# A change to a kernel

A Trainium2 kernel in Tile. Each change is traced through the code before it is run; then its result is given, and at the end why.

## The inputs

From the reference program:

~~~python
D_MODEL = 1024
BATCH = 1
SEQ = 2048
DEPTH = 1
GRID_W = 64
MEM_TOKENS = 256
MLSTM_HEADS = 4
MLSTM_QK_DIM = 64
MLSTM_V_DIM = 128
MLSTM_CHUNK = 64
MLSTM_CONV = 5
NA_HEADS = 8
NA_HEAD_DIM = 32
NA_WIN_ROWS = 8
NA_WIN_COLS = 16
MEM_HEADS = 4
MEM_HEAD_DIM = 64
N_BRANCH = 3
D_FF = 4 * D_MODEL
EPS = 1e-6
MLSTM_QK_W = MLSTM_HEADS * MLSTM_QK_DIM
MLSTM_V_W = MLSTM_HEADS * MLSTM_V_DIM
NA_W = NA_HEADS * NA_HEAD_DIM
MEM_W = MEM_HEADS * MEM_HEAD_DIM
IN_SPLITS = (2 * MLSTM_QK_W, MLSTM_V_W, MLSTM_V_W, 2 * MLSTM_HEADS, 2 * MLSTM_HEADS,
             3 * NA_W, MEM_W, N_BRANCH * D_MODEL)
D_IN = sum(IN_SPLITS)
kernel_name = 'hybrid_mlstm_natten_memxattn_block'
_drawn_inputs = setup_inputs
def setup_inputs(seed: int = 0) -> dict:
    key = jax.random.key(seed)
    ks = jax.random.split(key, 24)
    nrm = lambda k, shape, scale: jax.random.normal(k, shape, jnp.float32) * scale
    gain = lambda k, shape: 1.0 + 0.1 * jax.random.normal(k, shape, jnp.float32)
    L = DEPTH
    f_bias = (jnp.linspace(3.0, 6.0, MLSTM_HEADS, dtype=jnp.float32)[None, None, :]
              + nrm(ks[8], (L, 2, MLSTM_HEADS), 0.1))
    return {
        'x': nrm(ks[0], (BATCH, SEQ, D_MODEL), 1.0),
        'mem': nrm(ks[1], (BATCH, MEM_TOKENS, D_MODEL), 1.0),
        'g_mix': gain(ks[2], (L, D_MODEL)),
        'w_in': nrm(ks[3], (L, D_MODEL, D_IN), D_MODEL ** -0.5),
        'conv_w': nrm(ks[4], (L, MLSTM_CONV, 2 * MLSTM_QK_W), MLSTM_CONV ** -0.5),
        'conv_b': nrm(ks[5], (L, 2 * MLSTM_QK_W), 0.02),
        'b_igate': nrm(ks[6], (L, 2, MLSTM_HEADS), 0.1),
        'b_fgate': f_bias,
        'g_mlstm': gain(ks[7], (L, MLSTM_V_W)),
        'w_proj_mlstm': nrm(ks[9], (L, MLSTM_V_W, D_MODEL), MLSTM_V_W ** -0.5),
        'g_na_q': gain(ks[10], (L, NA_HEAD_DIM)),
        'g_na_k': gain(ks[11], (L, NA_HEAD_DIM)),
        'rpb': nrm(ks[12], (L, NA_HEADS, 2 * NA_WIN_ROWS - 1, 2 * NA_WIN_COLS - 1), 0.1),
        'w_proj_na': nrm(ks[13], (L, NA_W, D_MODEL), NA_W ** -0.5),
        'g_mem': gain(ks[14], (L, D_MODEL)),
        'w_mem_kv': nrm(ks[15], (L, D_MODEL, 2 * MEM_W), D_MODEL ** -0.5),
        'g_mem_q': gain(ks[16], (L, MEM_HEAD_DIM)),
        'g_mem_k': gain(ks[17], (L, MEM_HEAD_DIM)),
        'w_proj_mem': nrm(ks[18], (L, MEM_W, D_MODEL), MEM_W ** -0.5),
        'w_out': nrm(ks[19], (L, D_MODEL, D_MODEL), D_MODEL ** -0.5),
        'g_ffn': gain(ks[20], (L, D_MODEL)),
        'w_up': nrm(ks[21], (L, D_MODEL, D_FF), D_MODEL ** -0.5),
        'w_down': nrm(ks[22], (L, D_FF, D_MODEL), D_FF ** -0.5),
    }
def setup_inputs(seed=0):
    import zlib
    import numpy as np
    out = dict(_drawn_inputs(seed))
    spreads = {}
    factors = {'conv_b': 32.004,
     'b_igate': 64.0,
     'g_na_q': 6.629,
     'g_na_k': 6.582,
     'rpb': 28.737,
     'g_mem': 6.754,
     'g_mem_q': 8.0,
     'g_mem_k': 8.0,
     'g_mlstm': 7.255}
    for name, (base, spread) in spreads.items():
        noise = np.random.default_rng([zlib.crc32(name.encode()), seed]).standard_normal(out[name].shape)
        drawn = base * np.exp(spread * noise) if base else spread * noise
        out[name] = __import__('jax').numpy.asarray(drawn.astype(out[name].dtype))
    for name, factor in factors.items():
        out[name] = (out[name] * factor).astype(out[name].dtype)
    return out
~~~

## The kernel

This version passes the check below. Parts that the changes do not touch are left out, as marked.

~~~python
import numpy as np
import concourse.bass as bass
from concourse import mybir
F32 = mybir.dt.float32
F32R = mybir.dt.float32r
BF16 = mybir.dt.bfloat16
AF = mybir.ActivationFunctionType
ALU = mybir.AluOpType
AX = mybir.AxisListType
PSUM = bass.MemoryType.PSUM
DRAM = bass.MemoryType.DRAM
D = 1024
S = 2048
TB = 512
LOW = 200
LATER = 60
TICKS_2, START_2 = 4, 20
EV = {1: 2, 2: 2, 3: 9}
XT = 2
POOL_W = 4
LATER_3 = 6
STORE = 'sync'
ORDER_0 = (2, 3, 0, 1)
WSP, WRAW, AHEAD = 5, 3, 5
NB = S // TB
EPS = 1e-6
NEG = -1e30
FF = 4096
ROWS, GW = 32, 64
GATES_1 = [2, 3]
GATES_2 = [1, 0]
SPILL = [0, 1]
NA_RATE = {0: 1, 1: 1, 2: 1, 3: 2}
def units(g):
    def navm(w):
        return [(np.concatenate([w[q:q + 256, 2064:2576], w[q:q + 256, 1536:1552]], axis=1)
                 .reshape(2, 128, 528).transpose(1, 0, 2), 2) for q in range(0, 1024, 256)]
    def ch(w):
        return [(w[:, c:c + 128].reshape(8, 128, 128).transpose(1, 0, 2), 8) for c in range(0, w.shape[1], 128)]
    def tok(w):
        return [(w[q:q + 256, c:c + 512].reshape(2, 128, 512).transpose(1, 0, 2), 2)
                for c in range(0, w.shape[1], 512) for q in range(0, w.shape[0], 256)]
# ... lines 43 to 51 left out
def unit_index():
    shapes = dict(w_in=(D, 5648), w_mem_kv=(D, 512), w_proj_mlstm=(512, D), w_proj_na=(256, D),
                  w_proj_mem=(256, D), w_out=(D, D), w_up=(D, FF), w_down=(FF, D))
    out, n = {}, 0
    for name, us in units({k: np.zeros(v, np.int8) for k, v in shapes.items()}).items():
        out[name] = [(n + i, nk) for i, (_, nk) in enumerate(us)]
        n += len(us)
    return out
class Body:
    def __init__(self, tc, a):
        self.tc, self.nc, self.a = tc, tc.nc, a
        self.n = self.nw = 0
        self.streams, self.qkq, self.memq, self.aux_end = [], [], [], False
        self.na_ready, self.na_end, self.na_rate, self.tk = [], False, 1, 0
        self.jobs = []
        self.wplan, self.wready = self.plan(), []
    def t(self, tag, shape, bufs, dt=F32):
        self.n += 1
        return self.p_a.tile(list(shape), dt, name=f"{tag}_{self.n}", tag=tag, bufs=bufs)
    def ev(self):
        return self.t("ev", [128, 512], self.ev_bufs)
    def store(self, dst, src):
        getattr(self.nc, STORE).dma_start(dst, src)
    def ps(self, tag, shape=(128, 512)):
        self.n += 1
        return self.p_ps.tile(list(shape), F32, name=f"{tag}_{self.n}", tag=tag, padded_shape=[128, 512] if len(shape) == 2 else None)
    def tick(self):
        f = self.jobs.pop(0) if self.jobs else None
        if f:
            f()
        for g in list(self.streams):
            try:
                next(g)
            except StopIteration:
                self.streams.remove(g)
        self.tk = (self.tk + 1) % 4
    def drain(self):
        while self.streams:
            self.tick()
    def unit_stream(self, q, lanes):
        live = [None] * len(lanes)
        while q or any(live) or not self.aux_end:
            for i, ticks in enumerate(lanes):
                if self.tk not in ticks:
                    continue
                while live[i] or q:
# ... lines 98 to 101 left out
                    except StopIteration:
                        live[i] = None
            yield
    def plan(self):
        u = unit_index()
        out = list(u["w_mem_kv"])
        for b in range(NB):
            for n in ("naqk", "qk", "navm", "v"):
                out += u[n]
            if b in GATES_1:
                out += u["gate"]
            out += u["o"]
        for g in GATES_2:
            out += u["gate"]
        return out + (2 * (u["proj"] + u["w_out"]) + u["mlp"]) * (NB // 2)
    def fetch(self):
# ... lines 118 to 120 left out
        raw = self.p_w.tile([128, 1056], F32, name=f"wr_{self.n}", tag="wraw", bufs=WRAW)
        w = self.p_w.tile([128, 2, 1056], F32R, name=f"ws_{self.n}", tag="wsp", bufs=WSP)
# ... lines 123 to 125 left out
        nc.sync.dma_start(raw, self.a["w_units"][i] if i < first else self.a["w_navm"][i - first])
        prio = self.tc.cur_priority
        self.tc.cur_priority = prio + LATER
        nc.scalar.activation(w[:, 0], raw, AF.Copy)
        self.nw += 1
        eng = nc.gpsimd if self.nw % POOL_W == 0 else nc.vector
        eng.tensor_tensor(w[:, 1], raw, w[:, 0].bitcast(F32), ALU.subtract)
        self.tc.cur_priority -= LATER
        self.wready.append(w.rearrange("p l (k c) -> p l k c", k=nk))
    def take(self, n=4):
        while len(self.wready) < n + AHEAD and self.wplan:
            self.fetch()
        w, self.wready = self.wready[:n], self.wready[n:]
        return w
    def mm3(self, out, lhs, rhs, first, last):
        mm = self.nc.tensor.matmul
        mm(out, lhs[0], rhs[0], start=first, stop=False)
        mm(out, lhs[0], rhs[1], start=False, stop=False)
        mm(out, lhs[1], rhs[0], start=False, stop=last)
    def run(self):
        tc = self.tc
        with tc.tile_pool(name="c", bufs=1) as self.p_c, \
             tc.tile_pool(name="dr", bufs=1, space=DRAM) as self.p_d, \
             tc.tile_pool(name="w", bufs=1) as self.p_w:
            with tc.manual_schedule(engines={mybir.EngineType.PE}):
                self.phases()
    def psum(self, fn, **bufs):
        with self.tc.tile_pool(name="ps" + fn.__name__, bufs=1, space=PSUM) as pool:
            self.p_ps = PsPool(pool, bufs)
            fn()
    def phases(self):
# ... lines 157 to 159 left out
        with tc.tile_pool(name="h", bufs=1) as self.p_h:
            with tc.tile_pool(name="x", bufs=1) as self.p_x, \
                 tc.tile_pool(name="p1", bufs=1) as self.p_a:
                self.ev_bufs = EV[1]
                self.psum(self.phase_1, mm=2, tr=3, mx=3)
            with tc.tile_pool(name="p2", bufs=1) as self.p_a:
                self.ev_bufs = EV[2]
                self.psum(self.phase_2, mm=2, pn=2, mx=4)
            with tc.tile_pool(name="p3", bufs=1) as self.p_a:
                self.ev_bufs = EV[3]
                self.psum(self.phase_3, mm=5, tr=3)
        self.debug()
    def debug(self):
        for k, ap in self.a.items():
            if k.startswith("dbg_"):
                src = self.scr[k[4:]]
                if isinstance(src, list):
                    for i, s in enumerate(src):
                        self.nc.sync.dma_start(ap[i], s)
                else:
                    self.nc.sync.dma_start(ap, src)
    def consts(self):
        nc, a = self.nc, self.a
        ct = lambda name, shape, dt=F32: self.p_c.tile(shape, dt, name=name)
        self.ident = ct("ident", [128, 128])
        nc.vector.memset(self.ident, 0.0)
        nc.gpsimd.affine_select(out=self.ident, in_=self.ident, compare_op=ALU.not_equal, fill=1.0,
                                base=0, pattern=[[-1, 128]], channel_multiplier=1)
        self.mhalf = ct("mhalf", [128, 16])
        nc.vector.memset(self.mhalf, -0.5)
        self.gbc = ct("gbc", [128, D])
    def scratch(self):
        d = lambda name, shape, dt=F32: self.p_d.tile(shape, dt, name=name)
        self.scr = dict(
            qk=d("s_qk", [128, 4, S]),
            v=[d(f"s_v{b}", [TB, 512]) for b in range(NB)],
            og=[d(f"s_o{b}", [TB, 512]) for b in range(NB)],
            gate=[d(f"s_g{b}", [24, 128, TB]) for b in range(NB)],
            qs=d("s_qs", [128, 8, 2, 2, 2, 128]),
            ks=d("s_ks", [128, 2, 2, S]),
            vna=d("s_vna", [2, ROWS, 40, 256]),
            hf=[d(f"s_hf{c}", [128, 512]) for c in range(S // 128)],
            hna=d("s_hna", [128, 2, 2, S]),
            hmem=d("s_hmem", [128, 2, 2, S]),
            ig=d("s_ig", [8, S]),
            fg=d("s_fg", [8, S]),
            lf=d("s_lf", [8, S]),
            w=[[d(f"s_w{i}{b}", [4, TB]) for b in range(NB)] for i in range(2)],
            hm=[d(f"s_hm{b}", [128, 2, 4, TB]) for b in range(NB)],
            hT={b: d(f"s_hT{b}", [128, 2, 8, TB]) for b in SPILL},
        )
    def rstd(self, ss, n, tag):
        nc = self.nc
        k = ss.shape[1]
        self.n += 1
        r = self.p_c.tile([128, k], F32, name=f"rs_{self.n}", tag="rs" + tag, bufs=4)
        nc.gpsimd.tensor_scalar(r, ss, 1.0 / n, EPS, ALU.mult, ALU.add)
        nc.gpsimd.tensor_tensor(r, r, self.mhalf[:, :k], ALU.pow)
        return r
    def small(self, k, tag):
        self.n += 1
        return self.p_c.tile([128, k], F32, name=f"sm_{self.n}", tag=f"sm{tag}{k}", bufs=12)
    def prep(self, xt, gbc, out, junk):
        nc = self.nc
        ss = self.small(1, "x")
        nc.scalar.activation(junk, xt, AF.Square, accum_out=ss)
        r = self.rstd(ss, D, "x")
        nc.vector.scalar_tensor_tensor(out, xt, r, gbc, ALU.mult, ALU.mult)
    def trans_part(self, xh, dst, t, g):
        nc = self.nc
        p = self.ps("tr", (128, 4, 128))
        for j in range(4):
            nc.tensor.transpose(p[:, j], xh[:, j * 128:(j + 1) * 128], self.ident)
        hi = dst[:, 0, 4 * g:4 * g + 4, t * 128:(t + 1) * 128]
        lo = dst[:, 1, 4 * g:4 * g + 4, t * 128:(t + 1) * 128]
        nc.scalar.activation(hi, p, AF.Copy)
        nc.vector.tensor_tensor(lo, p, hi.bitcast(F32), ALU.subtract)
    def trans(self, xh, dst, t, later=0):
        jobs = [lambda g=g: self.trans_part(xh[:, g * 512:g * 512 + 512], dst, t, g) for g in range(2)]
        if later:
            self.jobs += [None] * (later - len(self.jobs) - 1) + jobs
        else:
            for f in jobs:
                f()
    def load_norm(self, src, gbc, gsrc=None):
        self.n += 1
        xt = self.p_x.tile([128, D], F32, name=f"xt_{self.n}", tag="xt", bufs=XT)
        self.nc.sync.dma_start(xt, src)
        if gsrc:
            self.nc.sync.dma_start(gbc, gsrc)
        junk = self.p_x.tile([128, D], BF16, name=f"xq_{self.n}", tag="xq", bufs=1)
        self.prep(xt, gbc, xt, junk)
        return xt
    def phase_1(self):
        nc, a = self.nc, self.a
        p_a = self.p_a
        self.xorder = [(0, t) for t in ORDER_0] + [(b, t) for b in range(1, NB) for t in range(4)]
        self.xhs = []
        self.hT = self.p_h.tile([128, 2, 8, TB], F32R, name="hT", tag="hT", bufs=1)
        self.streams = [self.unit_stream(self.qkq, [(1,)]), self.unit_stream(self.memq, [(0, 2)]), self.na_stream()]
        self.mem_setup()
        self.bif = p_a.tile([16, 1], F32, name="bif")
        nc.sync.dma_start(self.bif, a["b_if"])
        cw = p_a.tile([128, 4, 6], F32, name="cw")
        nc.sync.dma_start(cw, a["conv_wb"])
        self.cw = p_a.tile([128, 4, 6], F32, name="cws")
        nc.vector.tensor_scalar(self.cw[:, 0:2], cw[:, 0:2], 1.0 / 16, None, ALU.mult)
        nc.vector.tensor_scalar(self.cw[:, 2:4], cw[:, 2:4], 0.5, None, ALU.mult)
        self.halo = p_a.tile([128, 4, 4], F32, name="halo")
        nc.vector.memset(self.halo, 0.0)
        gna = p_a.tile([128, 2], F32, name="gna_raw")
        nc.sync.dma_start(gna, a["g_na"])
        self.gna = p_a.tile([128, 2], F32, name="gna")
        nc.vector.tensor_scalar(self.gna[:, 0:1], gna[:, 0:1], 32 ** -0.5, None, ALU.mult)
        nc.vector.tensor_copy(self.gna[:, 1:2], gna[:, 1:2])
        for b in range(NB):
            self.na_rate = NA_RATE[b]
            self.block_a(b)
        self.aux_end = self.na_end = True
        self.drain()
    def prep_x(self):
        if self.xorder:
            b, t = self.xorder.pop(0)
            r0 = b * TB + t * 128
            self.xhs.append((self.load_norm(self.a["x"][r0:r0 + 128], self.gbc), t))
    def trans_x(self, later=1):
        if self.xhs:
            xh, t = self.xhs.pop(0)
            self.trans(xh, self.hT, t, later)
    def lhs_tok(self, hT, k, t):
        sl = slice(t * 128, (t + 1) * 128)
        return hT[:, 0, k, sl], hT[:, 1, k, sl]
    def tok_group(self, lhsT, w, t, cols=slice(0, 512), every=2):
        p = self.ps("mm")[:, :cols.stop - cols.start]
        for k in range(8):
            wk = w[k // 2]
            self.mm3(p, self.lhs_tok(lhsT, k, t), (wk[:, 0, k % 2, cols], wk[:, 1, k % 2, cols]), k == 0, k == 7)
            if k % every == every - 1:
                self.tick()
        return p
    def ch_group(self, w, rhs, ks=range(8)):
        p = self.ps("mm")
        for k in ks:
            self.mm3(p, (w[:, 0, k], w[:, 1, k]), (rhs[:, 0, k], rhs[:, 1, k]), k == ks[0], k == ks[-1])
            if k % 2:
                self.tick()
        return p
    def block_a(self, b):
        nc, a = self.nc, self.a
        hT = self.hT
        w = self.take(4)
        for i, t in enumerate(ORDER_0 if b == 0 else range(4)):
            if i == 0 or b == 0 and i < 3:
                self.trans_x()
                self.prep_x()
            p = self.tok_group(hT, w, t)
            z = self.t("zna", [128, 512], 3)
            nc.scalar.activation(z, p, AF.Copy)
            self.qkq.append(self.na_qk(b, t, z.rearrange("p (a b) -> p a b", b=32)))
        if b in SPILL:
            self.store(self.scr["hT"][b], hT.bitcast(F32))
        for c in range(4):
            self.conv(b, c, self.ch_group(self.take(1)[0], hT))
        w = self.take(4)
        zif = self.t("zif", [128, 4, 16], 1)
        for t in range(4):
            p = self.tok_group(hT, w, t, slice(0, 256), 4)
            s = self.ev()[:, 0:256]
            nc.scalar.activation(s, p, AF.Copy)
            for half in range(2):
                for r in range(2):
                    p0 = r * 64 + half * 24
                    self.store(self.scr["vna"][half, 8 * b + 2 * t + r], s[p0:p0 + 40])
            p = self.tok_group(hT, w, t, slice(256, 528), 4)
            z = self.t("zm", [128, 256], 4)
            nc.vector.tensor_copy(z, p[:, 0:256])
            nc.scalar.activation(zif[:, t], p[:, 256:272], AF.Copy)
            self.memq.append(self.mem_unit(b, t, z))
        for g in {0: [0], 1: [1, 2], 2: [3, 4], 3: [5, 6, 7]}[b]:
            self.na_ready.append(g)
        self.jobs += [None, None, lambda: self.if_rows(b, zif)]
        w = self.take(4)
        for t in range(4):
            p = self.tok_group(hT, w, t)
            s = self.ev()
            nc.scalar.activation(s, p, AF.Copy)
            self.store(self.scr["v"][b][t * 128:(t + 1) * 128], s)
        if b in GATES_1:
            for j in range(24):
                self.gate(b, j)
        w = self.take(4)
        for t in range(4):
            if t:
                self.trans_x()
            self.prep_x()
            p = self.tok_group(hT, w, t)
            s = self.ev()
            nc.scalar.activation(s, p, AF.Tanh, scale=0.5)
            self.store(self.scr["og"][b][t * 128:(t + 1) * 128], s)
            if b == NB - 1:
                ts = slice(t * 128, (t + 1) * 128)
                nc.sync.dma_start(hT[:, :, :, ts].bitcast(F32), self.scr["hT"][GATES_2[0]][:, :, :, ts])
    def if_rows(self, b, zif):
        nc = self.nc
        p = self.ps("tr", (128, 4, 128))
        for t in range(4):
            nc.tensor.transpose(p[0:16, t], zif[:, t], self.ident)
        s = self.ev()
        nc.scalar.activation(s[0:16], p[0:16].rearrange("p a b -> p (a b)"), AF.Identity, bias=self.bif)
        for j, name in enumerate(("ig", "fg")):
            self.store(self.scr[name][:, b * TB:(b + 1) * TB], s[8 * j:8 * j + 8])
    def gate(self, b, j):
        p = self.ch_group(self.take(1)[0], self.hT)
        s = self.ev()
        self.nc.scalar.activation(s, p, AF.Tanh, scale=0.5)
        self.store(self.scr["gate"][b][j], s)
    def late_gates(self, more):
        while self.gq and more():
            b, j = self.gq.pop(0)
            if j == 0 and b != GATES_2[0]:
                for k in range(0, 8, 2):
                    self.nc.sync.dma_start(self.hT[:, :, k:k + 2].bitcast(F32), self.scr["hT"][b][:, :, k:k + 2])
                for _ in range(TICKS_2):
                    self.tick()
            self.gate(b, j)
    def phase_2(self):
        nc, a = self.nc, self.a
        self.ml_consts()
        self.ml_logsig()
        self.streams = [self.ml_stream()]
        self.gq = [(b, j) for b in GATES_2 for j in range(24)]
        self.late_gates(lambda: self.streams)
        self.drain()
    def ml_stream(self):
        for _ in range(START_2):
            yield
        dirs = [list(range(16)), list(range(15, -1, -1))]
        live = [[], []]
        when = {0: [(2, 0)], 1: [(1, 1), (2, 1), (0, 1)], 2: [(3, 0), (1, 2)], 3: [(1, 3)]}
        d = 0
        while any(dirs) or any(live[0]) or any(live[1]):
            c = dirs[d].pop(0) if dirs[d] else None
            if c is not None and c % 4 == (0, 3)[d]:
                self.ml_block(d, c // 4)
            live[d] = [None if c is None else self.ml_chunk(d, c)] + live[d][:3]
            for tick in range(4):
                for age, _ in when[tick]:
                    if age < len(live[d]) and live[d][age]:
                        next(live[d][age], None)
                yield
            if len(live[d]) == 4:
                live[d][3] = None
            d = 1 - d
    def conv(self, b, c, p):
        nc = self.nc
        last = b == NB - 1
        n = TB + 2 if last else TB
        self.n += 1
        z = self.p_a.tile([128, TB + 6], F32, name=f"cz_{self.n}", tag="cz", bufs=2)
        nc.vector.tensor_copy(z[:, 0:4], self.halo[:, c])
        nc.scalar.activation(z[:, 4:4 + TB], p, AF.Copy)
        if last:
            nc.vector.memset(z[:, 4 + TB:], 0.0)
        else:
            nc.vector.tensor_copy(self.halo[:, c], z[:, TB:TB + 4])
        prio = self.tc.cur_priority
        self.tc.cur_priority = prio + LOW
        y = self.p_a.tile([128, TB + 2], F32, name=f"cy_{self.n}", tag="cy", bufs=2)[:, :n]
        nc.vector.tensor_scalar(y, z[:, 0:n], self.cw[:, c, 0:1], self.cw[:, c, 5:6], ALU.mult, ALU.add)
        for k in range(1, 5):
            nc.vector.scalar_tensor_tensor(y, z[:, k:k + n], self.cw[:, c, k:k + 1], y, ALU.mult, ALU.add)
        th = self.p_a.tile([128, TB + 2], F32, name=f"ct_{self.n}", tag="cy", bufs=2)[:, :n]
        nc.scalar.activation(th, y, AF.Tanh, scale=8.0 if c < 2 else 1.0)
        nc.vector.scalar_tensor_tensor(y, th, 1.0, y, ALU.add, ALU.mult)
        j0 = 2 if b == 0 else 0
        t0 = b * TB - 2
        self.store(self.scr["qk"][:, c, t0 + j0:t0 + n], y[:, j0:n])
        self.tc.cur_priority -= LOW
    def ml_consts(self):
        nc, p = self.nc, self.p_a
        t = lambda name, shape, dt=F32: p.tile(shape, dt, name=name)
# ... lines 441 to 468 left out
    def row(self, tag, shape, bufs=2):
        self.n += 1
        return self.p_a.tile(list(shape), F32, name=f"{tag}_{self.n}", tag=tag, bufs=bufs)
    def quarters(self):
        x = self.ev()
        return [x[:, i * 128:i * 128 + 128] for i in range(4)]
    def ml_logsig(self):
        nc = self.nc
        view = lambda ap: ap.rearrange("r (s t) -> (r s) t", t=128)
        f, e, u, l = self.quarters()
        nc.sync.dma_start(f, view(self.scr["fg"]))
# ... lines 480 to 487 left out
        nc.vector.scalar_tensor_tensor(l, f, 0.0, l, ALU.min, ALU.subtract)
        self.store(view(self.scr["lf"]), l)
    def ml_block(self, d, b):
        nc = self.nc
# ... lines 492 to 495 left out
        P = {x: y[hs] for x, y in self.packs[n].items()}
        ig, lf, bs, m, w = (P[x] for x in "ifbmw")
        nc.sync.dma_start(ig, self.scr["ig"][4 * d:4 * d + 4, b * TB:(b + 1) * TB])
        nc.sync.dma_start(lf, self.scr["lf"][4 * d:4 * d + 4, b * TB:(b + 1) * TB])
        rev = (lambda x: x[:, ::-1]) if d else (lambda x: x)
        nc.vector.tensor_tensor_scan(rev(bs), self.reset[hs], rev(lf), 0.0, ALU.mult, ALU.add)
        cm, ce = (m[:, 1:], m[:, 0:1]) if d == 0 else (m[:, :TB], m[:, TB:])
# ... lines 503 to 519 left out
        nc.scalar.activation(w, w, AF.Exp)
        self.store(self.scr["w"][d][b], w)
        p = self.ps("mx", (128, 4, 128))
        for c in range(4):
# ... lines 524 to 527 left out
    def ml_chunk(self, d, c):
# ... lines 529 to 534 left out
        R = self.rows[d, b]
# ... lines 536 to 545 left out
        nc.gpsimd.tensor_tensor(rd[64:100], self.bd, R["rp"][:, cs].unsqueeze(1).to_broadcast([36, 4, 128]), ALU.mult)
        yield
        pd = self.ps("mx", (128, 4, 128))
        nc.tensor.matmul(pd, R["at"][:, cs], rd, start=True, stop=True)
        de = self.t(f"de{d}", [128, 4, 128], 1)
        nc.scalar.activation(de, pd, AF.Exp)
        nc.gpsimd.affine_select(out=de, in_=de, compare_op=ALU.is_ge, fill=0.0, base=0,
                                pattern=[[0, 4], [1, 128] if d == 0 else [-1, 128]],
                                channel_multiplier=-1 if d == 0 else 1)
        yield
        pt = self.t(f"pt{d}", [128, 4, 128], 2)
        par = lambda x, i: x.rearrange("p (a b) t -> p a b t", b=2)[:, :, i]
        psc = [self.ps("mx", (128, 2, 128)) for _ in range(2)]
        for j in range(2):
# ... lines 560 to 562 left out
        for i in range(2):
            nc.vector.tensor_tensor(par(pt, i), psc[i], par(de, i), ALU.mult)
        yield
        pkw = self.ps("mx")
        pk = pkw[:, 0:256].rearrange("p (a b) -> p a b", b=64)
# ... lines 568 to 576 left out
        if second:
            og = self.t(f"og{d}", [128, 512], 1)
            nc.sync.dma_start(og, self.scr["og"][b][cs])
            nc.vector.scalar_tensor_tensor(og, og, 1.0, self.gml, ALU.add, ALU.mult)
        yield
        if second:
            hf = self.t(f"hf{d}", [128, 4, 128], 1)
            nc.sync.dma_start(hf, self.scr["hf"][c].rearrange("t (h e) -> t h e", h=4))
        C = self.state[d]
        pn = [self.ps("pn", (128, 2, 129)) for _ in range(2)]
        for j in range(2):
            for h in (2 * j, 2 * j + 1):
                nc.tensor.matmul(pn[h % 2][:, j], pt[:, h], v1[:, h], start=True, stop=first)
            for h in (2 * j, 2 * j + 1) if not first else ():
                hp = slice((h % 2) * 64, (h % 2) * 64 + 64)
                nc.tensor.matmul(pn[h % 2][:, j], qw[hp, j], C[hp, j], start=False, stop=True)
        yield
        if not final:
            pu = self.ps("mx", (128, 2, 129))
            for h in range(4):
                hp = slice((h % 2) * 64, (h % 2) * 64 + 64)
                nc.tensor.matmul(pu[hp, h // 2], kw[:, h], v1[:, h], start=True, stop=True)
            Cn = self.row("C%d" % d, (128, 2, 129))
            for j in range(2):
                if first:
                    nc.vector.tensor_copy(Cn[:, j], pu[:, j])
                else:
                    nc.vector.scalar_tensor_tensor(Cn[:, j], C[:, j], wb[:, j, tl:tl + 1],
                                                   pu[:, j], ALU.mult, ALU.add)
            self.state[d] = Cn
        den = self.small(4, "l")
        for j in range(2):
            nc.scalar.activation(den[:, j::2], pn[j][:, :, 128], AF.Abs)
        nc.vector.tensor_tensor(den, den, R["em"][:, cc], ALU.max)
        rec = self.small(4, "l")
        nc.vector.reciprocal(rec, den)
        h = self.t(f"h{d}", [128, 4, 128], 2)
        for j in range(2):
            nc.vector.tensor_tensor(par(h, j), pn[j][:, :, 0:128],
                                    rec[:, j::2].unsqueeze(2).to_broadcast([128, 2, 128]), ALU.mult)
        if not second:
            self.store(self.scr["hf"][c], h.rearrange("p a b -> p (a b)"))
            return
        nc.vector.tensor_tensor(h, h, hf, ALU.add)
        ss = self.small(4, "l")
        for i in range(4):
            nc.scalar.activation(hf[:, i], h[:, i], AF.Square, accum_out=ss[:, i:i + 1])
        rs = self.rstd(ss, 128, "l")
        nc.vector.tensor_tensor(h, h, rs.unsqueeze(2).to_broadcast([128, 4, 128]), ALU.mult)
        h2 = h.rearrange("p a b -> p (a b)")
        nc.vector.tensor_tensor(h2, h2, og, ALU.mult)
        yield
        p = self.ps("tr", (128, 4, 128))
        for j in range(4):
            nc.tensor.transpose(p[:, j], h[:, j], self.ident)
        hm = self.t("hm", [128, 2, 4, 128], 1, F32R)
        nc.scalar.activation(hm[:, 0], p, AF.Copy)
        nc.vector.tensor_tensor(hm[:, 1], p, hm[:, 0].bitcast(F32), ALU.subtract)
        for l in range(2):
            self.store(self.scr["hm"][b][:, l, :, cs], hm[:, l].bitcast(F32))
        yield
    def na_qk(self, b, t, z):
        nc = self.nc
        sq = self.t("sq", [128, 16, 32], 1)
        nc.gpsimd.tensor_tensor(sq, z, z, ALU.mult)
        ss = self.small(16, "q")
        nc.vector.tensor_reduce(ss, sq, AX.X, ALU.add)
        r = self.rstd(ss, 32, "q")
        yield
        nc.vector.tensor_tensor(z, z, r.unsqueeze(2).to_broadcast([128, 16, 32]), ALU.mult)
        yield
        pt = self.ps("tr", (128, 4, 128))
        zf = z.rearrange("p a b -> p (a b)")
        for i in range(4):
            nc.tensor.transpose(pt[:, i], zf[:, i * 128:(i + 1) * 128], self.ident)
        if t % 2 == 0:
            self.stq = self.t("stq", [128, 2, 2, 2, 128], 1, F32R)
        rows = slice(t % 2 * 64, t % 2 * 64 + 64)
        g = self.gna[:, 0:1]
        for hg in range(2):
            pv = pt[:, hg].rearrange("p (r f c) -> p f r c", r=2, f=2)
            hi, lo = (self.stq[:, hg, l, :, rows].rearrange("p f (r c) -> p f r c", r=2) for l in range(2))
            nc.scalar.activation(hi, pv, AF.Copy, scale=g)
            for f in range(2):
                nc.vector.scalar_tensor_tensor(lo[:, f], pv[:, f], g, hi[:, f].bitcast(F32), ALU.mult, ALU.subtract)
        if t % 2 == 1:
            fl = lambda x: x.rearrange("p a b c d -> p (a b c d)")
            self.store(fl(self.scr["qs"][:, 2 * b + t // 2]), fl(self.stq).bitcast(F32))
        stk = self.t("stk", [128, 2, 2, 128], 1, F32R)
        g = self.gna[:, 1:2]
        nc.scalar.activation(stk[:, :, 0], pt[:, 2:4], AF.Copy, scale=g)
        nc.vector.scalar_tensor_tensor(stk[:, :, 1], pt[:, 2:4], g, stk[:, :, 0].bitcast(F32), ALU.mult, ALU.subtract)
        t0 = b * TB + t * 128
        self.store(self.scr["ks"][:, :, :, t0:t0 + 128].rearrange("p a b t -> p (a b) t"),
                   stk.rearrange("p a b t -> p (a b) t").bitcast(F32))
    def na_stream(self):
        todo, fetched, prev, ready = [], [], [None, None], []
        cur = last = None
        while True:
            while self.na_ready:
                g = self.na_ready.pop(0)
                todo += [(g, hg, half) for hg in range(2) for half in range(2)]
            if todo and not fetched and (cur is None or cur["h"] > 0):
                last = self.na_unit(*todo.pop(0), last)
                fetched.append(last)
            if cur is None and not fetched and self.na_end and not any(prev) and not ready:
                return
            lane = self.tk // 2
            if self.tk % 2 == 0:
                if prev[lane]:
                    self.na_transpose(*prev[lane])
                    if prev[lane][1] == 3:
                        ready.append(prev[lane][0])
                    prev[lane] = None
            else:
                for x in ready[:1] if lane == 0 else []:
                    ready.remove(x)
                    self.na_values(x)
                if lane == 1 or self.na_rate == 2:
                    if cur is None and fetched and fetched[0]["wait"] <= 0:
                        cur = fetched.pop(0)
                    if cur:
                        prev[lane] = self.na_scores(cur, cur["h"])
                        cur["h"] += 1
                        if cur["h"] == 4:
                            cur = None
            for u in fetched:
                u["wait"] -= 1
            yield
    def na_load_qk(self, g, hg, kr0, nr):
        nc = self.nc
        q = self.p_a.tile([96, 4, 256], F32R, name=f"naq{g}_{hg}", tag="naq", bufs=2)
        k = self.p_a.tile([96, 4, 11 * 64], F32R, name=f"nak{g}_{hg}", tag="nak", bufs=2)
        qs = self.scr["qs"][:, g, hg].rearrange("(h d) l f t -> d h l (f t)", d=32)
        ks = self.scr["ks"][:, hg, :, kr0 * 64:(kr0 + nr) * 64].rearrange("(h d) l t -> d h l t", d=32)
        for i, (lq, lk) in enumerate(((0, 0), (0, 1), (1, 0))):
            ds = slice(32 * i, 32 * i + 32)
            nc.sync.dma_start(q[ds].bitcast(F32), qs[:, :, lq])
            nc.sync.dma_start(k[ds, :, :nr * 64].bitcast(F32), ks[:, :, lk])
        return q, k
    def na_unit(self, g, hg, half, before):
# ... lines 718 to 725 left out
        for h in range(4):
            bias = self.p_a.tile([128, 440], F32, name=f"nab{g}_{hg}_{half}_{h}", tag="nab", bufs=4)
# ... lines 728 to 730 left out
        vt = self.p_a.tile([120, 4, 128], F32, name=f"nav{g}_{hg}_{half}", tag="nav", bufs=2)
        src = self.scr["vna"][half, kr0:kr0 + nr, :, hg * 128:(hg + 1) * 128].rearrange("r k c -> (r k) c")
        nf = nr // 3
        nc.sync.dma_start(vt[:, :nf], src[:nf * 120].rearrange("(j p) c -> p j c", p=120))
        nc.sync.dma_start(vt[:nr % 3 * 40, nf], src[nf * 120:])
        u["vt"] = vt
        return u
# ... lines 738 to 756 left out
    def na_transpose(self, u, h, sb):
        nc = self.nc
        nkt = len(u["kts"])
        ptp = self.ps("tr", (128, 4, 128))
        for j in range(nkt):
            nc.tensor.transpose(ptp[0:120, j], sb[:, j * 120:(j + 1) * 120], self.ident)
        pt = self.t("npt", [120, 4, 128], 4)
        if h % 2 == 0:
            nc.scalar.activation(pt[:, :nkt], ptp[0:120, :nkt], AF.Copy)
        else:
            nc.vector.tensor_copy(pt[:, :nkt], ptp[0:120, :nkt])
        u["pts"].append(pt)
    def na_values(self, u):
        nc = self.nc
        g, hg, half, ho, kts, pts = (u[x] for x in ("g", "hg", "half", "ho", "kts", "pts"))
        po = self.ps("mx")[:, 0:128]
        for j, (r0, n) in enumerate(kts):
            for h in range(4):
                nc.tensor.matmul(po[h * 32:(h + 1) * 32], u["vt"][:n * 40, j, h * 32:(h + 1) * 32], pts[h][:n * 40, j],
                                 start=j == 0, stop=j == len(kts) - 1, tile_position=(0, h * 32))
        hv = ho.rearrange("p l (r c) -> p l r c", c=64)[:, :, :, half * 32:half * 32 + 32]
        pv = po.rearrange("p (r c) -> p r c", c=32)
        nc.scalar.activation(hv[:, 0], pv, AF.Copy)
        nc.vector.tensor_tensor(hv[:, 1], pv, hv[:, 0].bitcast(F32), ALU.subtract)
        if half == 1:
            self.store(self.scr["hna"][:, :, hg, g * 256:(g + 1) * 256], ho.bitcast(F32))
    def mem_setup(self):
        nc, a, p_a = self.nc, self.a, self.p_a
        gbc = p_a.tile([128, 4 * 704], F32, name="gmem", tag="nak", bufs=2)[:, :D]
        for t in range(2):
            self.trans(self.load_norm(a["mem"][t * 128:(t + 1) * 128], gbc, t == 0 and a["g_mem"]), self.hT, t)
        w = self.take(4)
        nc.sync.dma_start(self.gbc, a["g_mix"])
        self.prep_x()
        gq = p_a.tile([128, 2], F32, name="gmqk_raw")
        nc.sync.dma_start(gq, a["g_mem_qk"])
        self.gmqk = p_a.tile([128, 2], F32, name="gmqk")
        nc.vector.tensor_scalar(self.gmqk[:, 0:1], gq[:, 0:1], 0.125, None, ALU.mult)
        nc.vector.tensor_copy(self.gmqk[:, 1:2], gq[:, 1:2])
        self.mk = p_a.tile([128, 2, 2, 256], F32R, name="mk")
        self.mv = p_a.tile([128, 2, 256], F32, name="mv")
        for t in range(2):
            if t:
                self.trans_x()
            p = self.tok_group(self.hT, w, t)
            z = self.t("zm", [128, 256], 4)
            nc.scalar.activation(z, p[:, 0:256], AF.Copy)
            nc.vector.tensor_copy(self.mv[:, t], p[:, 256:512])
            self.memq.append(self.mem_keys(t, z))
            self.prep_x()
    def mem_keys(self, t, z):
        yield from self.mem_norm(z)
        yield
        self.mem_trans(z, self.mk[:, :, :, t * 128:(t + 1) * 128], self.gmqk[:, 1:2])
    def mem_norm(self, z):
        nc = self.nc
        z4 = z.rearrange("p (h e) -> p h e", h=4)
        sq = self.t("sq", [128, 16, 32], 1).rearrange("p (h x) e -> p h (x e)", h=4)[:, :, 0:64]
        nc.gpsimd.tensor_tensor(sq, z4, z4, ALU.mult)
        ss = self.small(4, "m")
        nc.vector.tensor_reduce(ss, sq, AX.X, ALU.add)
        r = self.rstd(ss, 64, "m")
        yield
        nc.vector.tensor_tensor(z4, z4, r.unsqueeze(2).to_broadcast([128, 4, 64]), ALU.mult)
    def mem_trans(self, z, dst, g):
        nc = self.nc
        pt = self.ps("tr", (128, 4, 128))[:, 0:2]
        for p in range(2):
            nc.tensor.transpose(pt[:, p], z[:, p * 128:(p + 1) * 128], self.ident)
        nc.scalar.activation(dst[:, 0], pt, AF.Copy, scale=g)
        nc.vector.scalar_tensor_tensor(dst[:, 1], pt, g, dst[:, 0].bitcast(F32), ALU.mult, ALU.subtract)
    def mem_unit(self, b, t, z):
        nc = self.nc
        yield from self.mem_norm(z)
        yield
        q = self.t("mq", [128, 2, 2, 128], 1, F32R)
        self.mem_trans(z, q, self.gmqk[:, 0:1])
        yield
        yield
        es = []
        psc = [self.ps("mx", (128, 2, 256)) for _ in range(2)]
        for p in range(2):
            for i, (lq, lk) in enumerate(((0, 0), (0, 1), (1, 0))):
                for j in range(2):
                    js = slice(j * 64, j * 64 + 64)
                    nc.tensor.matmul(psc[j][:, p], q[js, lq, p], self.mk[js, lk, p], start=i == 0, stop=i == 2)
        for j in range(2):
            nm = self.small(2, "m")
            nc.vector.tensor_reduce(nm, psc[j], AX.X, ALU.max, negate=True)
            sm = self.small(2, "m")
            e = self.t("me", [128, 2, 256], 2)
            for p in range(2):
                nc.scalar.activation(e[:, p], psc[j][:, p], AF.Exp, bias=nm[:, p:p + 1], accum_out=sm[:, p:p + 1])
            rs = self.small(2, "m")
            nc.vector.reciprocal(rs, sm)
            nc.vector.tensor_tensor(e, e, rs.unsqueeze(2).to_broadcast([128, 2, 256]), ALU.mult)
            es.append(e)
        yield
        yield
        ptp = []
        for e in es:
            tp = self.ps("tr", (128, 4, 128))
            for p in range(2):
                for kt in range(2):
                    nc.tensor.transpose(tp[:, 2 * p + kt], e[:, p, kt * 128:(kt + 1) * 128], self.ident)
            pT = self.t("mpT", [128, 4, 128], 2)
            nc.scalar.activation(pT, tp, AF.Copy)
            ptp.append(pT)
            yield
        po = self.ps("mx", (128, 4, 128))
        for p in range(2):
            for kt in range(2):
                for j in range(2):
                    h = 2 * p + j
                    nc.tensor.matmul(po[j * 64:(j + 1) * 64, p], self.mv[:, kt, h * 64:(h + 1) * 64], ptp[j][:, 2 * p + kt],
                                     start=kt == 0, stop=kt == 1, tile_position=(0, j * 64))
        ho = self.t("mho", [128, 2, 2, 128], 1, F32R)
        nc.scalar.activation(ho[:, 0], po[:, 0:2], AF.Copy)
        nc.vector.tensor_tensor(ho[:, 1], po[:, 0:2], ho[:, 0].bitcast(F32), ALU.subtract)
        t0 = b * TB + t * 128
        self.store(self.scr["hmem"][:, :, :, t0:t0 + 128], ho.bitcast(F32))
    def phase_3(self):
        nc, a = self.nc, self.a
        A, C = (self.t(n, [128, 2, 8, TB], 1, F32R) for n in "AC")
        B = self.hT
        order = list(reversed(range(NB)))
        self.load_mix(order[0], A)
        nc.sync.dma_start(self.gbc, a["g_ffn"])
        self.late_gates(lambda: True)
        for i, b in enumerate(order):
            self.merge(b, A, B)
# ... lines 888 to 891 left out
            if i % 2:
                self.mlp(order[i - 1:i + 1], accs, (C, A), B, lambda: i + 1 < NB and self.load_mix(order[i + 1], A))
    def load_mix(self, b, mix):
        ts = slice(b * TB, (b + 1) * TB)
        for k in range(0, 8, 2):
            for l in range(2):
                if k < 4:
                    src = self.scr["hm"][b][:, l, k:k + 2]
                else:
                    src = self.scr["hna" if k < 6 else "hmem"][:, l, :, ts]
                self.nc.sync.dma_start(mix[:, l, k:k + 2].bitcast(F32), src)
    def merge(self, b, mix, yT):
        nc = self.nc
# ... lines 905 to 918 left out
    def out_proj(self, b, yT, xT):
        nc, a = self.nc, self.a
        acc = []
        for half in range(2):
            w = self.take(4)
            for t in range(4):
# ... lines 925 to 932 left out
                if half == 1:
                    ss = self.small(1, "x")
                    nc.scalar.activation(self.t("ev", [128, D], EV[3], BF16), acc[t], AF.Square, accum_out=ss)
                    r = self.rstd(ss, D, "x")
                    self.jobs += [None] * (LATER_3 - len(self.jobs) - 1)
                    for g in range(2):
                        xh, cs = self.ev(), slice(g * 512, g * 512 + 512)
                        nc.vector.scalar_tensor_tensor(xh, acc[t][:, cs], r, self.gbc[:, cs], ALU.mult, ALU.mult)
                        self.jobs.append(lambda xh=xh, t=t, g=g: self.trans_part(xh, xT, t, g))
        return acc
    def mlp(self, bs, accs, xTs, aT, then):
        nc, a = self.nc, self.a
        for c in range(FF // 512):
# ... lines 946 to 958 left out
            for half in range(2):
                w = self.take(2)
                for i in range(2):
                    for t in range(4):
                        p = self.ps("mm")
                        ts = slice(t * 128, (t + 1) * 128)
                        for k in range(4):
                            wk = w[k // 2]
                            self.mm3(p, (aT[:, 0, 4 * i + k, ts], aT[:, 1, 4 * i + k, ts]), (wk[:, 0, k % 2], wk[:, 1, k % 2]),
                                     k == 0, k == 3)
                        x = accs[i][t][:, half * 512:half * 512 + 512]
                        nc.vector.tensor_tensor(x, x, p, ALU.add)
                        if c == FF // 512 - 1:
                            r0 = bs[i] * TB + t * 128
                            self.store(a["out"][r0:r0 + 128, half * 512:half * 512 + 512], x)
class PsPool:
    def __init__(self, pool, bufs):
        self.pool, self.bufs = pool, bufs
    def tile(self, shape, dt, name, tag, padded_shape=None):
        n = int(np.prod(shape[1:]))
        if tag not in self.bufs:
            tag = "mx"
        t = self.pool.tile([128, 512], dt, name=name, tag=tag, bufs=self.bufs[tag])
        t = t[:, :n]
        if len(shape) == 3:
            t = t.rearrange("p (a b) -> p a b", b=shape[2])
        return t
# ... lines 986 to 1002 left out
def layout(inp):
    g = {k: (v[0] if k not in ("x", "mem") else v[0]) for k, v in inp.items()}
    bc = lambda v: np.ascontiguousarray(np.broadcast_to(v.reshape(1, -1), (128, v.size)))
    w = g["w_in"]
    bif = np.concatenate([g["b_igate"].reshape(8, 1), g["b_fgate"].reshape(8, 1)])
# ... lines 1008 to 1011 left out
    return dict(
# ... lines 1013 to 1015 left out
        g_na=np.stack([np.tile(g["g_na_q"], 4), np.tile(g["g_na_k"], 4)], axis=1),
        g_mem_qk=np.stack([np.tile(g["g_mem_q"], 2), np.tile(g["g_mem_k"], 2)], axis=1),
        rpb=_rpb_layout(g["rpb"]))
def kernel(**inputs):
# ... lines 1020 to 1024 left out
    for k, v in layout({k: np.asarray(v) for k, v in inputs.items()}).items():
        v = np.ascontiguousarray(v)
        arrays[f"in_{k}_dram"] = v
        a[k] = nc.dram_tensor(f"in_{k}_dram", v.shape, mybir.dt.from_np(v.dtype), kind="ExternalInput").ap()
    a["out"] = nc.dram_tensor("out_0_dram", (S, D), F32, kind="ExternalOutput").ap()
# ... lines 1030 to 1034 left out
~~~

## The check

Each version is built for the chip and then run in the instruction-level simulator with its race detector on. The run must end, and the outputs must be finite and agree with the reference within bounds. A version can fail by a data race, a semaphore race, a deadlock, NaN or inf, wrong values, a read of memory that it has not written, or a refusal by the build. The simulator fills memory that was never written with NaN and refuses most reads of bytes that still belong to an earlier tile. Tile gives a tile its slot at its first write; tiles of one tag take their slots in the order in which the code first writes them, while other ready work may be reordered; a deadlock over slots is found when the kernel is built.

## Change 1, to the kernel above

~~~diff
--- before.py
+++ after.py
@@ -317,7 +317,8 @@
             nc.scalar.activation(z, p, AF.Copy)
             self.qkq.append(self.na_qk(b, t, z.rearrange("p (a b) -> p a b", b=32)))
         if b in SPILL:
-            self.store(self.scr["hT"][b], hT.bitcast(F32))
+            for k in range(8):
+                self.jobs += [lambda k=k: self.store(self.scr["hT"][b][:, :, k], hT[:, :, k].bitcast(F32)), None]
         for c in range(4):
             self.conv(b, c, self.ch_group(self.take(1)[0], hT))
         w = self.take(4)
@@ -358,7 +359,13 @@
             self.store(self.scr["og"][b][t * 128:(t + 1) * 128], s)
             if b == NB - 1:
                 ts = slice(t * 128, (t + 1) * 128)
-                nc.sync.dma_start(hT[:, :, :, ts].bitcast(F32), self.scr["hT"][GATES_2[0]][:, :, :, ts])
+                src = self.scr["hT"][GATES_2[0]]
+                if t < 3:
+                    nc.sync.dma_start(hT[:, :, :, ts].bitcast(F32), src[:, :, :, ts])
+                else:
+                    for k in range(0, 8, 2):
+                        for l in range(2):
+                            nc.sync.dma_start(hT[:, l, k:k + 2, ts].bitcast(F32), src[:, l, k:k + 2, ts])
     def if_rows(self, b, zif):
         nc = self.nc
         p = self.ps("tr", (128, 4, 128))
@@ -642,6 +649,7 @@
         ss = self.small(16, "q")
         nc.vector.tensor_reduce(ss, sq, AX.X, ALU.add)
         r = self.rstd(ss, 32, "q")
+        yield
         yield
         nc.vector.tensor_tensor(z, z, r.unsqueeze(2).to_broadcast([128, 16, 32]), ALU.mult)
         yield
~~~

### Trace

1. The diff, hunk by hunk.
   - Hunk 1: the single `hT` spill for b in `SPILL` becomes 8 jobs alternating with `None`, 16 queue entries. It touches SBUF `hT` and DRAM `s_hT{b}`.
   - Hunk 2: in block 3, the reload of columns `ts` at t=3 is cut into 4×2 DMAs.
   - Hunk 3: one more `yield` in `na_qk` between `rstd` and the scaling of `z`. It touches the residence of `zna` (3 slots), the PE order, and the time of the `s_qs` and `s_ks` stores.

2. Hunk 1: can `hT` change before its last slice is stored? `tick` pops one entry. The transposes queued with later=1 are two jobs, gone within one 4-tick `tok_group`, so the queue is empty when the 16 entries arrive. Each conv `ch_group` ticks at k=1,3,5,7, so four groups make 16 ticks and use all 16 entries. The first new write to `hT` is `trans_x` in the `og` loop, far later in program order, and Tile orders that write after the stores. `k=k` binds the index. Both sides are [128,2,512]. This holds.

3. Hunk 2: are all columns covered? k=0,2,4,6 and l=0,1 give eight pieces [128,2,128], which tile the old [128,2,8,128]. The source is `s_hT1`, since `GATES_2[0]` is 1, filled during block 1. The overwrite follows the `tok_group` reading those columns, and Tile tracks that WAR. Closed.

4. Hunk 3: when does each unit run? Lane `(1,)` runs only at `tk` 1. `mem_setup` ticks 8 times, so block 0 starts at `tk` 0, and every group or pair of navm half-groups takes 4 ticks. The lane therefore runs once per 4-tick group. The lines inside the `while live[i] or q:` loop of `unit_stream` are partly left out; the visible `except StopIteration` / `live[i] = None` inside that loop shows that a finished unit lets the next start in the same tick.

5. Groups of block 0: G1–G4 qk, G5–G8 conv, G9–G12 navm, G13–G16 v. Unit 1 is queued after G1.
   - Before: three segments. U1 ends in G4, U2 in G6, U3 in G8, U4 in G10.
   - After: four segments. U1 runs G2, G3, G4, G5; U2 runs G5–G8; U3 runs G8–G11; U4 runs G11, G12, G13, G14.

6. Does the longer hold on `zna` deadlock? The fourth `z` needs U1's slot, released by U1's transposes in G5. With mm=2, G4's PSUM slot is next wanted by G6. PE meets the transposes in G5 before it needs that slot. No cycle here.

7. Who reads what U4 stores? After G12, block 0 does `self.na_ready.append(g)` with g=0. At G13's first tick (`tk` 0) `na_stream` fills `todo`; `cur` is None and `fetched` is empty, so it calls `self.na_unit(*todo.pop(0), last)`. Part of `na_unit` is left out, but `na_load_qk` prints the load: `qs = self.scr["qs"][:, g, hg]` and `ks` from `kr0 * 64`.

8. What is U4? `ORDER_0` is (2,3,0,1), so U4 is t=1. Its last segment runs `if t % 2 == 1:` and stores `scr["qs"][:, 2 * b + t // 2]`, which is index 0, the whole query block of g=0. It also stores `ks` tokens 128 to 255, rows 2 and 3, inside the window of group 0. That segment is traced at G14's second tick, five ticks after the call in step 7.

9. Could Tile still put the store first? Dependencies follow program order. The load comes first, so the later store is only held as a WAR. U1 and U2 (t=2, 3) wrote `qs[:, 1]`, so the DRAM tile exists, but `qs[:, 0]` has no earlier writer anywhere in the printed lines. The load therefore fetches never-written scratch, which the simulator holds as NaN. The old order had U4 done in G10, before G13.

10. Where does it go? The NaN lands in `naq` and `nak`, which feed the group 0 scores (`na_scores` is left out), then the values, `s_hna`, and the output. Whether the first report is of the NaN or of the unwritten read depends on the simulator; memory never written is filled with NaN.

11. Weighing: hunks 1 and 2 hold. The added `yield` moves block 0's last q/k store behind its first reader on every schedule, since the order is set by program order. The forecast is NaN on the way to the output, with a reported unwritten read as the second possibility.

Verdict before the run: it produces NaN or inf (chance of passing: 4 in 100).

### Result

The version produced NaN or inf.

~~~text
NonfiniteError: s_qs_86 has 32768 nan elements, 100%
~~~

## Trying a fix

Steps 7 to 9 of the trace found this fault. The 32768 elements of `s_qs_86`, 100% of them NaN, are one load `qs[:, :, lq]` in `na_load_qk`: 32 × 4 × 256. The second `yield` in `na_qk` sets it off. Group 0 must become ready only after U4 has stored.

~~~diff
--- before.py
+++ after.py
@@ -337,5 +337,5 @@
             nc.scalar.activation(zif[:, t], p[:, 256:272], AF.Copy)
             self.memq.append(self.mem_unit(b, t, z))
-        for g in {0: [0], 1: [1, 2], 2: [3, 4], 3: [5, 6, 7]}[b]:
+        for g in {0: [], 1: [1, 2], 2: [3, 4], 3: [5, 6, 7]}[b]:
             self.na_ready.append(g)
         self.jobs += [None, None, lambda: self.if_rows(b, zif)]
@@ -346,4 +346,6 @@
             nc.scalar.activation(s, p, AF.Copy)
             self.store(self.scr["v"][b][t * 128:(t + 1) * 128], s)
+            if b == 0 and t == 1:
+                self.na_ready.append(0)
         if b in GATES_1:
             for j in range(24):
~~~

Group 0 is now announced after G14, where U4 stores `qs` index 0 and the last keys, so its load is traced at G15 behind them. Its four units take about 16 groups and likely end before block 1 announces groups 1 and 2. Those first load group 1, whose late keys are long stored; groups 2 and 4 wait behind four units. The remaining risk is a slot or PSUM cycle from group 0's shift of eight ticks. Chance of passing: 88 in 100.

The patched version passed the check.

The patched version passed the check; it was not run on a chip. The patch cures the fault: group 0's load is traced after the last store it needs, and the added `yield` stays. It gives up group 0's overlap with two `v` groups. Blocks 1 to 3 still release before their last q/k unit ends, and lean on the order of `todo`. What the forecast says of group 1's keys rests on the left-out part of `na_unit`. No run tested hunk 1 or 2 alone.

## Why change 1 failed

The deciding rule is Tile's: the order in which the code traces two accesses fixes which depends on which. A store traced after a load can be ordered only behind it. The same load stands in the kernel before the change, protected there by the last unit of block 0 ending in group 10, ahead of the release.

A chip is harmed too (not run): the load would take whatever the DRAM scratch held.

The trace in hindsight. The forecast of the trace was right. Steps 5, 7, 8 and 9 decided it, and they hold on a recount.

Step 4 inferred the hand-over between units from partly left-out lines, and step 7 assumed that the left-out part of `na_unit` reaches `na_load_qk`; the message, whose count fits one `qs[:, :, lq]` load of `s_qs` that is NaN throughout, supports the second. The passing kernel supports the first: without that hand-over its last unit would end in group 13, one tick after the load. Step 10's open doubt is settled: the check reports NaN at the scratch read itself. Its `ks` remark rests on the unseen `kr0` and stays unconfirmed.

The patched version keeps all three hunks and moves only the release of group 0. That agrees with steps 2, 3 and 6, and places the fault in the order of release and store, not in the longer hold on `zna`.

To carry over. When a `yield` is added to a generator whose units run one after another in a lane, multiply the delay by the number of queued units and compare the last unit's store with the fixed point in the code that releases its reader.
